# Forward pass of a hybrid transformer with linear, softmax and differential attention

A Trainium2 kernel in Tile, and a series of changes to it. Each change is traced through the code, then its result is given.

The first block works on 272 tokens along the free axis, with segments traced in the sequence that `ORDER` names; `softmax_group` and `linear_group` treat three token groups of 16, 128 and 128. Weights stream through four raw tiles, and `Stream.emit` splits each into a rounded F32R part and a remainder, so that `mm3` and `mm3a` form each product from three matmuls into PSUM. The later stages hold 256 tokens as two tiles of `x`; `boundary` normalises them and returns, for `act_gemm`, a dictionary `at` of callbacks that lay out the second tile. Tile derives the waits from the traced reads and writes, and a slot of a tag passes on when every access of the tile that held it is done.

## The inputs

The reference program's inputs, by name, type and shape:

~~~text
x: float32 [1, 256, 1024]
meta_tokens: float32 [16, 1024]
mix_norm: float32 [2, 1024]
mlp_norm: float32 [2, 1024]
w_mlp_up: float32 [2, 1024, 4096]
w_mlp_down: float32 [2, 4096, 1024]
w_in: float32 [1, 1024, 2624]
hgrn_lb: float32 [1, 512]
hgrn_out_norm: float32 [1, 128]
mla_q_a_norm: float32 [1, 256]
mla_kv_a_norm: float32 [1, 256]
w_q_up: float32 [1, 256, 768]
w_kv_up: float32 [1, 256, 1024]
q_norm: float32 [1, 192]
k_norm: float32 [1, 192]
w_out: float32 [1, 1024, 1024]
pool_w: float32 [1, 4, 256, 256]
pool_scale: float32 [1, 1024]
p_2: float32 [2, 1, 256, 256]
g_pre_mix_2: float32 [2, 1024]
g_post_mix_2: float32 [2, 1024]
g_pre_ffn_2: float32 [2, 1024]
g_post_ffn_2: float32 [2, 1024]
g_pre_ple_2: float32 [2, 1024]
g_post_ple_2: float32 [2, 1024]
w_sc_in_2: float32 [1, 1024, 3072]
w_sc_conv_2: float32 [1, 3, 1024]
w_sc_out_2: float32 [1, 1024, 1024]
g_kv_2: float32 [1024]
w_kv_2: float32 [1024, 2048]
rel_bias_2: float32 [32, 8]
w_q_2: float32 [1, 1024, 1024]
diff_lambda_2: float32 [1, 4, 64]
g_subln_2: float32 [1, 128]
w_o_2: float32 [1, 1024, 1024]
w_ffn_up_2: float32 [2, 1024, 5632]
w_ffn_conv_2: float32 [2, 3, 5632]
w_ffn_down_2: float32 [2, 2816, 1024]
w_ple_gate_2: float32 [2, 1024, 1024]
w_ple_proj_2: float32 [2, 256, 1024]
~~~

## The kernel

This version passes the check below. Parts that the changes do not touch are left out, as marked.

~~~python
from contextlib import ExitStack
import math
import numpy as np
import concourse.bass as bass
import concourse.tile as tile
from concourse import mybir
from concourse._compat import with_exitstack
F32 = mybir.dt.float32
F32R = mybir.dt.float32r
I32 = mybir.dt.int32
AF = mybir.ActivationFunctionType
ALU = mybir.AluOpType
AX = mybir.AxisListType
PSUM = mybir.MemoryType.PSUM if hasattr(mybir, "MemoryType") else bass.MemoryType.PSUM
P = 128
D = 1024
KB = D // P
NM = 16
L = 272
FF = 4096
FF2 = 2816
NF2 = FF2 // P
EPS = 1e-6
NEG = -1.0e30
LAMBDA_INIT = 0.8 - 0.6 * math.exp(-0.3 * 1)
HP = 600
FFN_ORDER = [4, 0, 5, 1, 6, 2, 7, 3] + list(range(8, NF2))
SC_ORDER = (3, 0, 4, 1, 2, 5, 6, 7)
SC_FIRST = ((0, 1), (0, 2), (0, 0), (1, 1), (1, 2), (1, 0), (2, 1), (2, 2))
LEVELS = (32, 16, 8, 4, 2, 1)
def _blk(w, k, m):
    return w[k * P:(k + 1) * P, m * P:(m + 1) * P]
def _swap(w):
    half = w.shape[-1] // 2
    return np.concatenate([w[..., half:], w[..., :half]], axis=-1)
# ... lines 36 to 43 left out
def _up(w, m):
    return np.concatenate([_blk(w, k, m) for k in range(KB)], axis=1)
# ... lines 46 to 53 left out
def _kv_k(w):
    return np.concatenate([_blk(w, k, 2 * h) for h in range(4) for k in range(2)], axis=1)
def _kv_v(w):
    v = np.concatenate([w[:, 256 * h + P:256 * h + 256] for h in range(4)], axis=1)
    return np.concatenate([v[:P], v[P:]], axis=1)
def _rows(w, k):
    return w[k * P:(k + 1) * P]
ORDER = ("L16 cq ckv kr Q0 L32 L8 K0 K1 RK Q1 KR L2 L1 v2 kd RQ v0 vv v3 v1 L4 S0 eb vt S2 st H1 S1 g2 g1 H0 g0 g3").split()
ON_POOL = (5, 7, 9, 11, 12, 13, 16, 23, 25, 28, 29, 30, 31, 32)
SEG_IN = {"cq": ["cq0", "cq1"], "ckv": ["ckv0", "ckv1"], "kr": ["kr"], **{f"{a}{j}": [f"{a}{j}"] for j in range(4) for a in "vg"}}
def weight_plan():
    plan = []
    def add(key, fn):
        plan.append((key, fn))
    def ins(ts):
        for t in ts:
            add(("in", t), lambda a, t=t: _in_tile(a["w_in"][0], t))
    ins([a + str(i) for a in "fq" for i in range(4)])
    for seg in ORDER:
        if seg == "K0":
            add(("kvk", 0), lambda a: _kv_k(a["w_kv_up"][0]))
        elif seg in ("Q0", "Q1"):
            add(("qup", int(seg[1])), lambda a, i=int(seg[1]): _q_up(a["w_q_up"][0], i))
        elif seg == "vv":
            add(("kvv", 0), lambda a: _kv_v(a["w_kv_up"][0]))
        else:
# ... lines 80 to 93 left out
    def proj(i):
        for k in range(2):
            add(("proj", i, k), lambda a, i=i, k=k: _rows(a["w_ple_proj_2"][i], k))
# ... lines 97 to 132 left out
def _fm(v):
    v = np.asarray(v)
    return v.reshape(-1, P).T
COLS = {}
def pack_cols(a):
    out, off = [], 0
    def add(name, m):
        nonlocal off
        m = np.asarray(m)
        COLS[name] = (off, m.shape[1])
        out.append(m)
        off += m.shape[1]
    def rope(g):
        r = g[P:]
        return np.concatenate([_swap(r), r])[:, None]
# ... lines 148 to 164 left out
ROWS = ["g_pre_mix_2", "g_post_mix_2", "g_pre_ffn_2", "g_post_ffn_2", "g_pre_ple_2", "g_post_ple_2"]
def pack_rows(a):
    rows = [np.asarray(a[n])[i] for n in ROWS for i in range(2)] + [np.asarray(a["g_kv_2"])]
    return np.ascontiguousarray(np.stack(rows))
def row_of(name, i=0):
    return 12 if name == "g_kv_2" else 2 * ROWS.index(name) + i
# ... lines 171 to 174 left out
    def add(name, m):
        nonlocal off
        where[name] = (off, m.shape[1])
        parts.append(m.astype(np.float32))
        off += m.shape[1]
# ... lines 180 to 204 left out
CONSTS, CWHERE = const_tables()
NCONST = CONSTS.shape[1] - P
@with_exitstack
def tile_forward(ctx: ExitStack, tc: tile.TileContext, wts, hT_in, pT_in, cols_in, rows_in, gsub_in, lam_in,
                 relb_in, consts_in, hot_in, out, dbg=None, stop=None):
    nc = tc.nc
    V, S, G, T = nc.vector, nc.scalar, nc.gpsimd, nc.tensor
    plan = [k for k, _ in weight_plan()]
    const = ctx.enter_context(tc.tile_pool(name="const", bufs=1, reuse_waits="tile"))
    dram = ctx.enter_context(tc.tile_pool(name="dram", bufs=1, space=bass.MemoryType.DRAM))
    banks = {}
    def psum_pool(stack, name, nmm, nsm, nacc):
        banks["pool"] = stack.enter_context(
            tc.tile_pool(name=name, bufs=1, space=bass.MemoryType.PSUM, reuse_waits="tile"))
        banks["n"] = {"mm": nmm, "sm": nsm, "acc": nacc}
    def ps(name="mm", tag="mm"):
        return banks["pool"].tile([P, 512], F32, tag=tag, name=name, bufs=banks["n"][tag])
    def sm(name="sm"):
        return ps(name, "sm")
    cols = const.tile([P, cols_in.shape[1]], F32, name="cols")
    eye = const.tile([P, P], F32, name="eye")
    eps = const.tile([P, 1], F32, name="eps")
    V.memset(eps, EPS)
    mhalf = const.tile([P, 12], F32, name="mhalf")
    V.memset(mhalf, -0.5)
    def col(name, j=0, n=1):
        o = COLS[name][0] + j
        return cols[:, o:o + n]
    rawp = ctx.enter_context(tc.tile_pool(name="rawp", bufs=4))
    splitA = ctx.enter_context(tc.tile_pool(name="splitA", bufs=5))
    FIRST = 2
    class Stream:
# ... lines 237 to 245 left out
        def widen(self, pool):
            self.wide, self.first, self.limit, self.ahead = pool, self.limit, len(plan), 6
        def load(self, upto):
            while self.loaded < min(upto, self.limit):
                n = self.loaded
                src = self.raw[n] = rawp.tile([P, 1024], F32, tag="raw", name="raw")
                for c in self.cuts.get(n, (slice(0, 1024),)):
                    nc.sync.dma_start(src[:, c], wts[n][:, c])
                    self.between(c.stop)
                self.loaded += 1
        def emit(self, upto):
            while self.done < min(upto, self.limit, self.cap):
                n = self.done
                self.load(n + 1)
                src = self.raw.pop(n)
                pool = splitA if self.wide is None or (n - self.first) % 8 >= 3 else self.wide
                hi = pool.tile([P, 1024], F32R, tag="hi", name="hi")
                lo = pool.tile([P, 1024], F32R, tag="lo", name="lo")
                for c in self.cuts.get(n, (slice(0, 1024),)):
                    S.activation(hi[:, c], src[:, c], AF.Copy)
                    (G if n in ON_POOL else V).tensor_tensor(lo[:, c], src[:, c], hi[:, c].bitcast(F32), ALU.subtract)
                self.parts[n] = (hi, lo)
                self.done += 1
            if self.wide is not None:
                self.load(self.done + 4)
        def get(self, *key):
            n = self.used
            assert plan[n] == key, (plan[n], key)
            self.used += 1
            self.emit(n + 1 + self.ahead)
            return self.parts.pop(n)
    ws = Stream()
    def mm3(o, wh, wl, xh, xl, start, stop):
        T.matmul(o, wh, xh, start=start, stop=False)
        T.matmul(o, wh, xl, start=False, stop=False)
        T.matmul(o, wl, xh, start=False, stop=stop)
    def mm3a(o, xh, xl, wh, wl, start, stop):
        T.matmul(o, xh, wh, start=start, stop=False)
        T.matmul(o, xh, wl, start=False, stop=False)
        return T.matmul(o, xl, wh, start=False, stop=stop)
    def split(hi, lo, src, eng=V):
        ins = S.activation(hi, src, AF.Copy)
        return ins, eng.tensor_tensor(lo, src, hi.bitcast(F32), ALU.subtract)
    TG = ((0, NM), (NM, NM + P), (NM + P, L))
    blk1 = ExitStack()
    main1 = blk1.enter_context(tc.tile_pool(name="main1", bufs=1, reuse_waits="tile"))
    h = main1.tile([P, KB, L], F32, name="h")
    uh = main1.tile([P, KB, L], F32R, name="uh")
    ul = main1.tile([P, KB, L], F32R, name="ul")
    R2 = main1.tile([P, L], F32, name="R2")
# ... lines 296 to 306 left out
    ctabp = mixs.enter_context(tc.tile_pool(name="ctab", bufs=1, reuse_waits="tile"))
    ctab = ctabp.tile([P, NCONST], F32, name="ctab")
    nc.sync.dma_start(ctab, consts_in[:, 0:NCONST])
    V.tensor_copy(eye, ctab[:, CWHERE["eye"][0]:CWHERE["eye"][0] + P])
    def ct(name):
        o, n = CWHERE[name]
        return ctab[:, o:o + n]
    ones = const.tile([P, P], F32, name="ones")
    V.memset(ones, 1.0)
    zero = const.tile([P, 1], F32, name="zero")
    V.memset(zero, 0.0)
    def rstd_exp(o, src, n):
        S.activation(o, src, AF.Ln, bias=eps, scale=1.0 / n)
        S.activation(o, o, AF.Exp, scale=-0.5)
    mx = mixs.enter_context(tc.tile_pool(name="mx", bufs=1, reuse_waits="tile"))
    def T4(name, dt=F32):
        return mx.tile([P, 4 * L], dt, tag="T4", name=name, bufs=13)
    def row1(name, tag="row", bufs=4):
        return mx.tile([P, L], F32, tag=tag, name=name, bufs=bufs)
    def row(name):
        return rowp.tile([P, L], F32, tag="row", name=name, bufs=4)
    rowp = mx
    def v4(t):
        return t.rearrange("p (h t) -> p h t", h=4)
    def hs(t, j, n=1):
        return t[:, j * L:(j + n) * L]
    def hg_split(m, gname, t0=0):
        S.activation(uh[:, m, t0:], h[:, m, t0:], AF.Copy, scale=col(gname, m))
        V.scalar_tensor_tensor(ul[:, m, t0:], h[:, m, t0:], col(gname, m), uh[:, m, t0:].bitcast(F32), ALU.mult, ALU.subtract)
# ... lines 336 to 342 left out
    def in_gemm(t):
        wh, wl = ws.get("in", t)
        o = ps("z" + t, "sm" if t[0] == "f" else "mm")
        for k in range(KB):
            mm3(o[:, :L], wh[:, k * P:(k + 1) * P], wl[:, k * P:(k + 1) * P], uh[:, k, :], ul[:, k, :], k == 0, k == KB - 1)
        return o[:, :L]
# ... lines 349 to 356 left out
    r0 = mx.tile([P, L], F32, name="r0")
    rstd_exp(r0, pss[:, :L], D)
    def in_tile(t, dst):
        V.tensor_tensor(dst, in_gemm(t), r0, ALU.mult)
    lbw = mx.tile([P, 4], F32, name="lbw")
    lbs = mx.tile([P, 4], F32, name="lbs")
    lb = mx.tile([P, 4], F32, name="lb")
    l1m = mx.tile([P, 4], F32, name="l1m")
# ... lines 365 to 372 left out
    for pair in range(2):
        F, A, E, B_ = (hs(t, 2 * pair, 2) for t in (kT, Ab, Eg, b))
# ... lines 375 to 394 left out
    att = [mx.tile([n, 4, n], F32, name=f"att{i}") for i, n in enumerate((NM, P, P))]
    def att_level(kt, qt, m, groups):
        for gi in groups:
            a0, a1 = TG[gi]
            n = a1 - a0
            w = n if m == 0 else n // 2
            def right(t):
                return t if m == 0 else t.rearrange("p (b g) -> p b g", g=2 * m)[:, :, m:2 * m]
# ... lines 403 to 414 left out
    def level(m):
        X = T4("X")
        QK = T4("QK")
        if m >= 16:
            def parts(t):
                w = v4(t)[:, :, NM:L].rearrange("p h (n g) -> p h n g", g=2 * m)
                return w[:, :, :, 0:m], w[:, :, :, m:2 * m], w[:, :, :, m - 1:m]
        else:
            def parts(t):
                w = t.rearrange("p (n g) -> p n g", g=2 * m)
                return w[:, :, 0:m], w[:, :, m:2 * m], w[:, :, m - 1:m]
        bl, br, bm = parts(b)
        bm = bm.to_broadcast(list(br.shape))
        xl, xr, _ = parts(X)
        V.tensor_tensor(xr, br, bm, ALU.subtract)
        V.tensor_tensor(xl, bm, bl, ALU.subtract)
        if m >= 16:
            S.activation(v4(X)[:, :, NM:L], v4(X)[:, :, NM:L], AF.Exp)
        else:
            S.activation(X, X, AF.Exp)
        G.tensor_tensor(parts(QK)[1], parts(q)[1], xr, ALU.mult)
        V.tensor_tensor(parts(QK)[0], parts(kT)[0], xl, ALU.mult)
        att_level(QK, QK, m, (1, 2) if m >= 16 else (0, 1, 2))
# ... lines 438 to 440 left out
    def latent(name, gname):
        cz = T4("cz")
        sq = hs(cz, 2, 2)
        for j in range(2):
            in_tile(f"{name}{j}", hs(cz, j))
            S.activation(hs(sq, j), hs(cz, j), AF.Square)
        pss = sm("pss")
        for j in range(2):
            T.matmul(pss[:, :L], ones, hs(sq, j), start=(j == 0), stop=(j == 1))
        r = row1("rlat")
        rstd_exp(r, pss[:, :L], 256)
        hl = T4(name, F32R).rearrange("p (a k t) -> p a k t", a=2, k=2)
        hi, lo = hl[:, 0], hl[:, 1]
        for j in range(2):
            V.scalar_tensor_tensor(hs(cz, j), hs(cz, j), col(gname, j), r, ALU.mult, ALU.mult)
        split(hi.rearrange("p k t -> p (k t)"), lo.rearrange("p k t -> p (k t)"), hs(cz, 0, 2))
        lat[name] = (hi, lo)
    krs = mx.tile([P, L], F32, name="krs")
    krr = mx.tile([P, L], F32, name="krr")
    def rotary_key():
        in_tile("kr", krz)
        S.activation(krs, krz, AF.Square)
        V.scalar_tensor_tensor(krm, krz, col("kr"), ct("cs"), ALU.mult, ALU.mult)
        pf = sm("pf")
        T.matmul(pf[:, :L], ct("fold"), krm, start=True, stop=True)
        S.activation(krr, pf[:, :L], AF.Copy)
    vT, sg = T4("vT"), T4("sg")
    for t in (vT, sg):
        G.memset(t[:, 0:1], 0.0)
    QN, QR, KN, KR, RK, RQ = [], [], [], [], [], []
    rqk = mx.tile([P, 24], F32, name="rqk")
    def heads_rstd(sq, scale, bias, c0):
        pq = sm("prq")
        for hd in range(4):
            for gi, (a0, a1) in enumerate(TG):
                c = 3 * hd + gi
                T.matmul(pq[:, c:c + 1], sq[:, hd * L + a0:hd * L + a0 + P], ones[:, 0:1], start=True, stop=True)
        r = rqk[:, c0:c0 + 12]
        V.tensor_scalar(r, pq[:, 0:12], scale, bias, ALU.mult, ALU.add)
        G.tensor_tensor(r, r, mhalf, ALU.pow)
        return [r[:, 3 * hd:3 * hd + 3] for hd in range(4)]
    def key_heads(i):
        ch, cl = lat["ckv"]
        if i == 0:
            lat["wk"] = ws.get("kvk", 0)
            lat["sqk"] = T4("sqk")
        wkh, wkl = lat["wk"]
        sqk = lat["sqk"]
        for hd in (2 * i, 2 * i + 1):
            o = sm("pk")[:, :L]
            for k in range(2):
                s0 = (hd * 2 + k) * P
                mm3(o, wkh[:, s0:s0 + P], wkl[:, s0:s0 + P], ch[:, k, :], cl[:, k, :], k == 0, k == 1)
            S.activation(hs(sqk, hd), o, AF.Square)
            G.tensor_tensor(hs(sqk, hd)[64:P], hs(sqk, hd)[64:P], krs[64:P], ALU.add)
            t = row1("KN", f"KN{hd}", 1)
            S.activation(t, o, AF.Copy, scale=col("kn"))
            KN.append(t)
    def query_heads(i):
        qh, ql = lat["cq"]
        if i == 0:
            lat["sqq"] = T4("sqq")
        sqq = lat["sqq"]
        wh, wl = ws.get("qup", i)
        for hd in (2 * i, 2 * i + 1):
            o2 = [sm("pqn")[:, :L], sm("pqr")[:, :L]]
            for part in range(2):
                for k in range(2):
                    s0 = ((hd % 2) * 4 + part * 2 + k) * P
                    mm3(o2[part], wh[:, s0:s0 + P], wl[:, s0:s0 + P], qh[:, k, :], ql[:, k, :], k == 0, k == 1)
            sqr = row1("sqr", "sqh", 2)
            S.activation(hs(sqq, hd), o2[0], AF.Square)
            S.activation(sqr, o2[1], AF.Square)
            G.tensor_tensor(hs(sqq, hd)[64:P], hs(sqq, hd)[64:P], sqr[64:P], ALU.add)
            t = row1("QN", f"QN{hd}", 1)
            S.activation(t, o2[0], AF.Copy, scale=col("qn"))
            QN.append(t)
            qm = row1("qm")
            V.scalar_tensor_tensor(qm, o2[1], col("qr"), ct("cs"), ALU.mult, ALU.mult)
            pf = sm("pf")
            T.matmul(pf[:, :L], ct("fold"), qm, start=True, stop=True)
            t = mx.tile([P, L], F32, name=f"QR{hd}")
            S.activation(t, pf[:, :L], AF.Copy)
            QR.append(t)
    def scaled_keys():
        for hd in range(4):
            pr = sm("prk")
            for gi, (a0, a1) in enumerate(TG):
                n = a1 - a0
                T.matmul(pr[:, a0:a1], RK[hd][:, gi:gi + 1].to_broadcast([P, P]), eye[:, 0:n], start=True, stop=True)
            V.tensor_tensor(KN[hd], pr[:, :L], KN[hd], ALU.mult)
            t = mx.tile([P, L], F32, name=f"KR{hd}")
            V.tensor_tensor(t, pr[:, :L], krr, ALU.mult)
            KR.append(t)
    vatt = []
    def values():
        ch, cl = lat["ckv"]
        wvh, wvl = ws.get("kvv", 0)
        for gi, (a0, a1) in enumerate(TG):
            o = sm("pvv")
            for k in range(2):
                mm3a(o, ch[:, k, a0:a0 + P], cl[:, k, a0:a0 + P], wvh[:, k * 512:(k + 1) * 512], wvl[:, k * 512:(k + 1) * 512],
                     k == 0, k == 1)
            t = mx.tile([P, 512], F32, name=f"vatt{gi}")
            S.activation(t, o, AF.Copy)
            vatt.append(t)
    ptm = mx.tile([P, 512], F32, name="ptm")
    G.memset(ptm, 0.0)
    def softmax_group(gi):
        a0, a1 = TG[gi]
        n = a1 - a0
        heads = range(4)
        pr = T4("pr")
        prv = pr[0:n].rearrange("p (h t) -> p h t", h=4)[:, :, 0:a1]
        mxv = mx.tile([n, 4], F32, tag="mxv", name="mxv", bufs=2)
        smv = mx.tile([n, 4], F32, tag="smv", name="smv", bufs=2)
        for hd in heads:
            sv = sm("psc")[0:n, 0:a1]
            T.matmul(sv, QN[hd][:, a0:a1], KN[hd][:, 0:a1], start=True, stop=False)
            T.matmul(sv, QR[hd][:, a0:a1], KR[hd][:, 0:a1], start=False, stop=True)
            if gi:
                V.memset(sv[0:64, a1 - 64:a1], NEG)
            V.tensor_reduce(mxv[:, hd:hd + 1], sv, AX.X, ALU.max)
            V.tensor_scalar(prv[:, hd, :], sv, mxv[:, hd:hd + 1], RQ[hd][0:n, gi:gi + 1], ALU.subtract, ALU.mult)
            S.activation(prv[:, hd, :], prv[:, hd, :], AF.Exp, accum_out=smv[:, hd:hd + 1])
        V.reciprocal(smv, smv)
        yield
        ptb = T4("ptb")
        for hd in heads:
            V.tensor_scalar(prv[:, hd, :], prv[:, hd, :], smv[:, hd:hd + 1], None, ALU.mult)
            pt = sm("ptr")
            for ki in range(gi + 1):
                k0 = TG[ki][0]
                kn = P if gi else NM
                T.transpose(pt[0:kn, ki * P:ki * P + n], prv[:, hd, k0:k0 + kn], eye[0:n, 0:n])
            S.activation(ptm[0:NM, hd * P:hd * P + n], pt[0:NM, 0:n], AF.Copy)
            if gi:
                (V.tensor_copy if hd % 2 else (lambda o, i: S.activation(o, i, AF.Copy)))(ptb[:, hd * L:hd * L + gi * P], pt[:, P:P + gi * P])
        yield
        for pair in range(2):
            po = sm("po")
            for j in range(2):
                hd = 2 * pair + j
                for ki in range(gi + 1):
                    rhs = ptm[:, hd * P:hd * P + n] if ki == 0 else ptb[:, hd * L + (ki - 1) * P:hd * L + ki * P]
                    T.matmul(po[:, j * n:(j + 1) * n], vatt[ki][:, hd * P:(hd + 1) * P], rhs, start=(ki == 0), stop=(ki == gi))
            eh, el = (v4(e)[:, 2 * pair:2 * pair + 2, a0:a1] for e in ea[1])
            ins, _ = split(eh, el, po[:, 0:2 * n].rearrange("p (h t) -> p h t", h=2))
        yield ins
    def to_tokens(src, name):
        res = []
        for gi, (a0, a1) in enumerate(TG):
            n = a1 - a0
            pt = sm("pt")
            for j in range(4):
                T.transpose(pt[0:n, j * P:(j + 1) * P], src[:, j * L + a0:j * L + a1], eye)
            d = mx.tile([n, 512], F32, name=f"{name}{gi}")
            S.activation(d, pt[0:n, :], AF.Copy)
            res.append(d)
        return res
    tok = {}
    eb, kd, qe = T4("eb"), T4("kd"), T4("qe")
    elast = mx.tile([P, 4, 4], F32, name="elast")
    def decay():
        S.activation(eb, b, AF.Exp)
        G.tensor_tensor(qe, q, eb, ALU.mult)
        V.tensor_copy(elast.unsqueeze(3), v4(eb)[:, :, NM:L].rearrange("p h (n g) -> p h n g", g=64)[:, :, :, 63:64])
    def decayed_keys():
        bm, br = v4(b)[:, :, 0:NM], v4(b)[:, :, NM:L].rearrange("p h (n g) -> p h n g", g=64)
        V.tensor_tensor(v4(kd)[:, :, 0:NM], bm[:, :, NM - 1:NM].to_broadcast([P, 4, NM]), bm, ALU.subtract)
        V.tensor_tensor(v4(kd)[:, :, NM:L].rearrange("p h (n g) -> p h n g", g=64),
                        br[:, :, :, 63:64].to_broadcast([P, 4, 4, 64]), br, ALU.subtract)
        S.activation(kd, kd, AF.Exp)
        G.tensor_tensor(kd, kd, kT, ALU.mult)
        tok["k"] = to_tokens(kd, "ktok")
    states = [None]
    def state(gi, p0, cn):
        pst = sm("pst")
        for hd in range(4):
            T.matmul(pst[:, hd * P:(hd + 1) * P], tok["k"][gi][p0:p0 + cn, hd * P:(hd + 1) * P],
                     tok["v"][gi][p0:p0 + cn, hd * P:(hd + 1) * P], start=True, stop=True)
        st = states[-1]
        ns = mx.tile([P, 512], F32, tag="st", name="st", bufs=3)
        if st is None:
            S.activation(ns, pst, AF.Copy)
        else:
            for hd in range(4):
                V.scalar_tensor_tensor(ns[:, hd * P:(hd + 1) * P], st[:, hd * P:(hd + 1) * P],
                                       elast[:, hd, len(states) - 2:len(states) - 1], pst[:, hd * P:(hd + 1) * P],
                                       ALU.mult, ALU.add)
        states.append(ns)
    def all_states():
        for c in ((0, 0, NM), (1, 0, 64), (1, 64, 64), (2, 0, 64)):
            state(*c)
    on = T4("on")
    def linear_group(gi):
        a0, a1 = TG[gi]
        n = a1 - a0
        po = sm("poh")
        pv = po[:, 0:4 * n]
        ovs = pv.rearrange("p (h t) -> p h t", h=4)
        for hd in range(4):
            T.matmul(ovs[:, hd, :], tok["v"][gi][:, hd * P:(hd + 1) * P], att[gi][:, hd, :], start=True, stop=(gi == 0))
            if gi:
                for ci in range(2):
                    c0 = a0 + 64 * ci
                    T.matmul(ovs[:, hd, ci * 64:ci * 64 + 64], states[2 * gi - 1 + ci][:, hd * P:(hd + 1) * P],
                             qe[:, hd * L + c0:hd * L + c0 + 64], start=False, stop=(ci == 1))
        t = on[:, 4 * a0:4 * a1]
        S.activation(t, pv, AF.Square)
        yield
        pss = sm("pss")
        T.matmul(pss[:, 0:4 * n], ones, t, start=True, stop=True)
        rstd_exp(t, pss[:, 0:4 * n], P)
        V.scalar_tensor_tensor(t, pv, col("onorm"), t, ALU.mult, ALU.mult)
        yield
    ea = [None, (T4("eah", F32R), T4("eal", F32R))]
    soft = {}
    def run(gen):
        for _ in gen:
            pass
    def scores_2():
        soft[2] = softmax_group(2)
        next(soft[2])
    seg = {"cq": lambda: latent("cq", "qa"), "ckv": lambda: latent("ckv", "kva"), "kr": rotary_key,
           "KR": scaled_keys, "RK": lambda: RK.extend(heads_rstd(lat["sqk"], 1.0 / 192, EPS, 12)), "RQ": lambda: RQ.extend(heads_rstd(lat["sqq"], 1.0, 192.0 * EPS, 0)),
           "vv": values, "vt": lambda: tok.update(v=to_tokens(vT, "vtok")), "eb": decay, "kd": decayed_keys, "st": all_states, "S2": scores_2}
    for i in range(2):
        seg[f"K{i}"] = lambda i=i: key_heads(i)
        seg[f"Q{i}"] = lambda i=i: query_heads(i)
        seg[f"S{i}"] = lambda i=i: run(softmax_group(i))
        seg[f"H{i}"] = lambda i=i: run(linear_group(i))
    for name in ORDER:
        if name[0] == "L":
            level(int(name[1:]))
        elif name[0] in "vg" and name[1:].isdigit():
            in_tile(name, hs(vT if name[0] == "v" else sg, int(name[1:])))
        else:
            seg[name]()
    lin = linear_group(2)
    next(lin)
    next(soft[2])
    next(lin)
    done = next(soft[2])
    with tc.issue_after(done.ins):
        silu = S.activation(sg, sg, AF.Silu)
    with tc.issue_after(silu.ins):
        S.preload_act_table_set("natural_log_exp_and_others")
    ea[0] = (T4("ebh", F32R), T4("ebl", F32R))
    for gi, (a0, a1) in enumerate(TG):
        rv = on[:, 4 * a0:4 * a1].rearrange("p (h t) -> p h t", h=4)
        V.tensor_tensor(rv, rv, v4(sg)[:, :, a0:a1], ALU.mult)
        split(v4(ea[0][0])[:, :, a0:a1], v4(ea[0][1])[:, :, a0:a1], rv)
    class SumSq:
        def __init__(self, t0, tag="mm"):
            self.o = ps("pssq", tag)
            self.t0, self.n = t0, 0
        def add(self, m):
            if self.n == 0:
                sq = self.sum = rowp.tile([P, L], F32, tag="sqsum", name="sqsum", bufs=1)
# ... lines 701 to 707 left out
        def total(self):
            for i, t in enumerate((self.sum, self.sq)):
                T.matmul(self.o[:, self.t0:L], ones, t[:, self.t0:], start=i == 0, stop=i == 1)
            return self.o[:, :L]
# ... lines 712 to 746 left out
    splitB = ctx.enter_context(tc.tile_pool(name="splitB", bufs=3, side="right", reuse_waits="tile"))
    ws.widen(splitB)
    xp = ctx.enter_context(tc.tile_pool(name="xp", bufs=1, side="right", reuse_waits="tile"))
    x = [xp.tile([P, D], F32, name=f"x{t}") for t in range(2)]
    def gain(name, i=0):
        g = xp.tile([P, D], F32, tag="gain", name="gain", bufs=2)
        nc.sync.dma_start(g, rows_in[row_of(name, i)].partition_broadcast(P))
        return g
    tmp1 = blk1.enter_context(tc.tile_pool(name="tmp1", bufs=1, reuse_waits="tile"))
    rowp = tmp1
    def open_hidden(name):
        st = ExitStack()
        pool = st.enter_context(tc.tile_pool(name=name, bufs=1, reuse_waits="tile"))
        return st, [[pool.tile([P, 8, L], F32R, name=f"a{c}{i}") for i in range(4)] for c in "hl"]
    hid, (ah, al) = open_hidden("hid0")
    def relu_sq(o, m, t0):
        t = tmp1.tile([P, L], F32, tag="rl", name="rl", bufs=3)
        S.activation(t[:, t0:], o[:, t0:L], AF.Relu)
        S.activation(t[:, t0:], t[:, t0:], AF.Square)
        split(ah[m // 8][:, m % 8, t0:], al[m // 8][:, m % 8, t0:], t[:, t0:])
    def up_gemm(i, m, t0):
        wh, wl = ws.get(f"up{i}", m)
        o = ps("pup")
        for k in range(KB):
            mm3(o[:, t0:L], wh[:, k * P:(k + 1) * P], wl[:, k * P:(k + 1) * P], uh[:, k, t0:], ul[:, k, t0:], k == 0, k == KB - 1)
        relu_sq(o, m, t0)
    def split_p(raw, parts):
        split(parts[:, 0:512], parts[:, 512:1024], raw)
        return [parts[:, 512 * j:512 * j + 512].rearrange("p (k t) -> p k t", k=2) for j in range(2)]
    biasD = dram.tile([KB, 384], F32, name="biasD")
    def bias_rows():
        relb = xp.tile([33, KB], F32, name="relb")
        V.memset(relb[32:33, :], NEG)
        nc.gpsimd.dma_start(relb[0:32, :], relb_in)
        hot = tmp1.tile([33, 384], F32, tag="hot", name="hot", bufs=1)
# ... lines 782 to 784 left out
        evec = tmp1.tile([KB, 384], F32, tag="hot", name="evec", bufs=1)
        S.activation(evec, pe[0:KB, 0:384], AF.Copy)
        nc.gpsimd.dma_start(biasD, evec)
    nlam = xp.tile([P, 1], F32, name="nlam")
    def minus_lambda():
        lv = xp.tile([1, 256], F32, name="lv")
        nc.gpsimd.dma_start(lv, lam_in)
        lp = xp.tile([1, 2, 64], F32, name="lp")
        lvv = lv.rearrange("p (a b c) -> p a b c", a=2, b=2)
        V.tensor_tensor(lp, lvv[:, :, 0, :], lvv[:, :, 1, :], ALU.mult)
        ls = xp.tile([1, 2], F32, name="ls")
        V.tensor_reduce(ls, lp, AX.X, ALU.add)
        S.activation(ls, ls, AF.Exp)
        l1 = xp.tile([1, 2], F32, name="l1")
# ... lines 799 to 813 left out
    praw = xp.tile([P, D], F32, tag="gain", name="pin", bufs=2)
    for i in range(2):
        nc.gpsimd.dma_start(praw[:, i * 512:(i + 1) * 512], pT_in[i].rearrange("p k t -> p (k t)"))
    p0 = split_p(praw[:, 0:512], xp.tile([P, D], F32R, tag="gain", name="pin", bufs=2))
    ss = None
    for m in range(KB):
# ... lines 820 to 825 left out
        t = tmp1.tile([P, L], F32, tag="rl", name="dn", bufs=3)
# ... lines 827 to 838 left out
    biasT = dram.tile([P, KB, 256], F32, name="biasT")
    pool_st = ExitStack()
    tmp2 = pool_st.enter_context(tc.tile_pool(name="tmp2", bufs=1, reuse_waits="tile"))
    def bias_tables():
        anti = tmp2.tile([P, P], F32, name="anti")
        nc.gpsimd.dma_start(anti, consts_in[:, NCONST:NCONST + P])
        for i in range(4):
            hank = tmp2.tile([P, 2, 256], F32, tag="hank", name="hank", bufs=4)
# ... lines 847 to 849 left out
            bsb = tmp2.tile([P, 512], F32, tag="bsb", name="bsb", bufs=2)
# ... lines 851 to 854 left out
    def windows(g, eng):
        win, w = zs[g], 1
        while w < 2 << g:
            nw = tmp2.tile([P, 2, L], F32, tag=f"wp{g // 2}", name="wp", bufs=4)
# ... lines 859 to 863 left out
    for g in (2, 3, 0, 1):
        wh, wl = wp[g // 2]
        z = zs[g] = tmp2.tile([P, 2, L], F32, name=f"zp{g}")
# ... lines 867 to 873 left out
        if r1 is None:
            r1 = tmp2.tile([P, L], F32, name="rp")
# ... lines 876 to 881 left out
    prj = [[dram.tile([P, D], F32, name=f"prj{i}{t}") for t in range(2)] for i in range(2)]
# ... lines 883 to 892 left out
    pes = [tmp2.tile([P, 512], F32, name=f"pe{n}") for n in range(8)]
    proj(0, *p0, pes[0:4])
    p1 = split_p(praw[:, 512:1024], tmp2.tile([P, D], F32R, name="p1"))
# ... lines 896 to 924 left out
    r2t = [tmp1.tile([P, 1], F32, name=f"r2t{t}") for t in range(2)]
    po = ps("pst1")
    for m in range(KB):
        sq = row("sqh")
        S.activation(sq[:, NM:], h[:, m, NM:], AF.Square)
        if m == 0:
            ssum = tmp1.tile([P, L], F32, name="ssum")
# ... lines 932 to 938 left out
    marks = []
    def act_gemm(key, nk, xh, xl, tail, mid=lambda: None, last=False, bound=True, at={}):
        acc = [[ps(f"acc{t}", "acc") for _ in range(2)] for t in range(2)]
        held = {}
        if bound:
            ws.cap = ws.used + nk + 8 - tail
        def one(t, k, ns=(0, 1)):
            wh, wl = held[k]
            for n in ns:
                ins = mm3a(acc[t][n], xh(k, t), xl(k, t), wh[:, n * 512:(n + 1) * 512],
                           wl[:, n * 512:(n + 1) * 512], k == 0, k == nk - 1)
            return ins
# ... lines 951 to 975 left out
    def halves(src):
        return src if isinstance(src, list) else [src[:, n] for n in H2]
    x01 = [xp.tile([P, 1], F32, name=f"x01{t}") for t in range(2)]
    for t in range(2):
        V.tensor_copy(x01[t], r2t[t])
    def fin_mlp(t, then):
        for i, n in enumerate(H2):
            V.scalar_tensor_tensor(x[t][:, n], acc[t][i], x01[t], x[t][:, n], ALU.mult, ALU.add)
            then(i)
# ... lines 985 to 987 left out
    def dump():
        for t in range(2):
            nc.sync.dma_start(dbg[t * P:(t + 1) * P, :], x[t])
# ... lines 991 to 994 left out
    t2 = ctx.enter_context(tc.tile_pool(name="t2", bufs=1, reuse_waits="tile"))
    up_ = ctx.enter_context(tc.tile_pool(name="u2", bufs=1, reuse_waits="tile"))
    def big(name):
        return t2.tile([P, D], F32, tag="xn", name=name, bufs=4)
    def row_rstd(src, between=lambda ins: None):
        s = t2.tile([P, 4], F32, tag="ss", name="ss", bufs=4)
        junk = t2.tile([P, 512], mybir.dt.bfloat16, tag="junk", name="junk", bufs=1)
        for i, v in enumerate(halves(src)):
            square = S.activation(junk, v, AF.Square, accum_out=s[:, i:i + 1])
            if i == 0:
                between(square)
        V.tensor_scalar(s[:, 2:3], s[:, 0:1], 1.0 / D, EPS, ALU.mult, ALU.add)
        V.scalar_tensor_tensor(s[:, 3:4], s[:, 1:2], 1.0 / D, s[:, 2:3], ALU.mult, ALU.add)
        r = t2.tile([P, 1], F32, tag="rs", name="rs", bufs=8)
        G.tensor_tensor(r, s[:, 3:4], mhalf[:, 0:1], ALU.pow)
        return r, square
    def new_u(name):
        return (up_.tile([P, KB, 256], F32R, tag="uh", name=name + "h", bufs=1),
                up_.tile([P, KB, 256], F32R, tag="ul", name=name + "l", bufs=1))
    def features_of(u, t, i, xn):
        pt = ps("ptf")
        for k in range(4):
            T.transpose(pt[:, k * P:(k + 1) * P], xn[:, (4 * i + k) * P:(4 * i + k + 1) * P], eye)
        pv = pt.rearrange("p (k t) -> p k t", k=4)
        with tc.high_priority(offset=HP):
            return split(u[0][:, 4 * i:4 * i + 4, t * P:(t + 1) * P], u[1][:, 4 * i:4 * i + 4, t * P:(t + 1) * P], pv)
    def normed(t, g, r=None):
        xn = big("xn")
        for n in H2:
            if r is None:
                V.tensor_tensor(xn[:, n], x[t][:, n], g[:, n], ALU.mult)
            else:
                V.scalar_tensor_tensor(xn[:, n], x[t][:, n], r, g[:, n], ALU.mult, ALU.mult)
        return xn
    def lay_out(u, xns):
        for t in range(2):
            for i in range(2):
                features_of(u, t, i, xns[t])
# ... lines 1033 to 1041 left out
    def post_fin(acc, g):
        def fin(t, then):
            return post_norm(acc[t], t, g, then)
        fin.lead = 3
        return fin
    def boundary(fin, u, g):
        rr, xns = [], {}
        def scaled(t):
            def then(i):
                if i == 0:
                    xns[t] = big("xn")
                V.tensor_tensor(xns[t][:, H2[i]], x[t][:, H2[i]], g[:, H2[i]], ALU.mult)
            return then
        for t in range(2):
            with ExitStack() as order:
                if t == 1:
                    for ins in laid:
                        order.enter_context(tc.issue_after(ins.ins))
                with tc.high_priority(offset=HP):
                    square = fin(t, scaled(t))
            def prepare(n, ins):
                with ExitStack() as order:
                    if ins is not None:
                        order.enter_context(tc.issue_after(ins.ins))
                    ws.emit(ws.used + n)
            if t == 0:
                ws.cap = len(plan)
                prepare(fin.lead + 8 - len(marks), square)
                with tc.high_priority(offset=HP), tc.issue_after(marks[fin.lead].ins):
                    laid = [features_of(u, 0, i, xns[0]) for i in range(2)][1]
                prepare(5, laid[0])
            else:
                prepare(8, square)
            rr.append(row_rstd(x[t])[0])
        return rr, {fin.lead + 1 + i: lambda i=i: features_of(u, 1, i, xns[1]) for i in range(2)}
    def half(a, t):
        return a[:, :, t * P:(t + 1) * P]
    def ws_tile(key, u, o):
        wh, wl = ws.get(*key)
        for k in range(KB):
            mm3(o, wh[:, k * P:(k + 1) * P], wl[:, k * P:(k + 1) * P], u[0][:, k, :], u[1][:, k, :], k == 0, k == KB - 1)
        return o
    def first_tiles(key, ux, rr, at, u, g):
        xns = []
        at[6] = lambda: xns.extend(normed(t, g, rr[t]) for t in range(2))
        def mid():
            lay_out(u, xns)
        acc = act_gemm(key, KB, lambda k, t: half(ux[0], t)[:, k], lambda k, t: half(ux[1], t)[:, k], KB, mid, bound=False, at=at)
        tok = []
        for t in range(2):
            y = big("ft")
# ... lines 1093 to 1095 left out
        def block(n):
            o = ps("pfb", "acc")[:, 0:256]
            for t in range(2):
                T.transpose(o[:, t * P:(t + 1) * P], tok[t][:, n * P:(n + 1) * P], eye)
            return o
        return block
    def conv(dst, src, names, j):
        S.activation(dst, src, AF.Copy, scale=col(names + "2", j))
        V.scalar_tensor_tensor(dst[:, 1:], src[:, 0:255], col(names + "1", j), dst[:, 1:], ALU.mult, ALU.add)
        V.scalar_tensor_tensor(dst[:, 2:], src[:, 0:254], col(names + "0", j), dst[:, 2:], ALU.mult, ALU.add)
    def short_conv(fin):
        g = gain("g_pre_mix_2", 0)
        hs = ExitStack()
        hp = hs.enter_context(tc.tile_pool(name="hidc", bufs=1, reuse_waits="tile"))
        sh = hp.tile([P, KB, 256], F32R, name="sh")
        sl = hp.tile([P, KB, 256], F32R, name="sl")
        rr, at = boundary(fin, (sh, sl), g)
        gp = gain("g_post_mix_2", 0)
        def tail(j, pc, pu, pb):
            gc = t2.tile([P, 256], F32, tag="f1", name="gc", bufs=3)
            S.activation(gc, pc, AF.Copy)
            V.tensor_tensor(gc, pu, gc, ALU.mult)
            y = t2.tile([P, 256], F32, tag="f2", name="y", bufs=3)
# ... lines 1119 to 1134 left out
    def conv_ffn(i, fin):
        g = gain("g_pre_ffn_2", i)
        hs = ExitStack()
        hp = hs.enter_context(tc.tile_pool(name="hidf", bufs=1, reuse_waits="tile"))
        fa = [hp.tile([P, NF2 - KB, 256], F32R, name="fa" + c) for c in "hl"]
        ux = [hp.tile([P, KB, 256], F32R, name="fb" + c) for c in "hl"]
        def fpart(c, f):
            return fa[c][:, f, :] if f < NF2 - KB else ux[c][:, f - (NF2 - KB), :]
        rr, at = boundary(fin, ux, g)
        gp = gain("g_post_ffn_2", i)
        def gate_tail(f, pg):
            a = t2.tile([P, 256], F32, tag="f1", name="a", bufs=3)
            conv(a, pg, f"fc{i}_", f)
            S.activation(a, a, AF.Silu)
            return a
        def up_tail(f, pu, a):
            c = t2.tile([P, 256], F32, tag="f2", name="c", bufs=3)
            conv(c, pu, f"fc{i}_", NF2 + f)
            G.tensor_tensor(c, c, a, ALU.mult)
            split(fpart(0, f), fpart(1, f), c, G)
# ... lines 1155 to 1163 left out
    def ple(i, fin):
        g = gain("g_pre_ple_2", i)
        hs = ExitStack()
        hp = hs.enter_context(tc.tile_pool(name="pjp", bufs=1, reuse_waits="tile"))
        u = [hp.tile([P, KB, 256], F32R, name="pl" + c) for c in "hl"]
# ... lines 1169 to 1171 left out
        for t in range(2):
            w = hp.tile([P, D], F32, name=f"pj{t}")
            nc.sync.dma_start(w, prj[i][t])
            pj.append(w)
        acc = act_gemm(("pleg", i), KB, lambda k, t: half(u[0], t)[:, k], lambda k, t: half(u[1], t)[:, k], KB, last=i == 1, at=at)
        def done(t, then):
            s = big("sgm")
            for i, n in enumerate(H2):
# ... lines 1180 to 1184 left out
            return square
        done.lead = 4
        return done
    def diff_attention(fin):
        gkv = gain("g_kv_2")
        gq = gain("g_pre_mix_2", 1)
        u = new_u("kv")
        rr, at = boundary(fin, u, gkv)
        att_s = ExitStack()
        ap_ = att_s.enter_context(tc.tile_pool(name="attp", bufs=1, reuse_waits="tile"))
        uo = (ap_.tile([P, KB, 256], F32R, name="uoh"), ap_.tile([P, KB, 256], F32R, name="uol"))
        uq = (ap_.tile([P, KB, 256], F32R, name="uqh"), ap_.tile([P, KB, 256], F32R, name="uql"))
        Rb = ap_.tile([P, 256], F32, name="Rb")
        xqs = []
        at[7] = lambda: xqs.extend(normed(t, gq) for t in range(2))
        def queries():
            lay_out(uq, xqs)
            pr = ps("prr")
            for t in range(2):
                T.matmul(pr[:, t * P:(t + 1) * P], rr[t].to_broadcast([P, P]), eye, start=True, stop=True)
            S.activation(Rb, pr[:, 0:256], AF.Copy)
        rq = [ap_.tile([P, 1], F32, name=f"rq{t}") for t in range(2)]
        for t in range(2):
            V.tensor_scalar(rq[t], rr[t], 0.125, None, ALU.mult)
        gs = ap_.tile([P, P], F32, name="gs")
        nc.gpsimd.dma_start(gs, gsub_in[0].partition_broadcast(P))
        V.tensor_scalar(gs, gs, 1.0 - LAMBDA_INIT, None, ALU.mult)
        acc = act_gemm(("wv",), KB, lambda k, t: half(u[0], t)[:, k], lambda k, t: half(u[1], t)[:, k], KB, queries, bound=False, at=at)
        vk = [ap_.tile([P, D], F32, name=f"vk{t}") for t in range(2)]
        for t in range(2):
            for i, n in enumerate(H2):
                S.activation(vk[t][:, n], acc[t][i], AF.Copy, scale=rr[t])
        gp = gain("g_post_mix_2", 1)
        kts, qts, ats, pos, ons = {}, {}, {}, {}, {}
        def kq(key, hd, uu, store, tag):
            o = ws_tile((key, hd), uu, ps("pkq")[:, 0:256])
            d = ap_.tile([P, 256], F32, tag=tag, name=tag, bufs=3)
# ... lines 1222 to 1226 left out
        def softmax(hd):
            kt, qt = kts.pop(hd), qts.pop(hd)
            biasb = ap_.tile([P, 256], F32, tag="biasb", name="biasb", bufs=2)
            nc.sync.dma_start(biasb, biasT[:, hd, :])
            for t in range(2):
# ... lines 1232 to 1236 left out
                lg = ap_.tile([P, 2 * n], F32, tag=f"lg{t}", name="lg", bufs=4 - t)
# ... lines 1238 to 1240 left out
                mv = ap_.tile([P, 2], F32, tag="mv", name="mv", bufs=4)
                V.tensor_reduce(mv, lgv, AX.X, ALU.max, negate=True)
                sm = ap_.tile([P, 2], F32, tag="sm", name="sm", bufs=4)
# ... lines 1244 to 1250 left out
        def pv(hd):
# ... lines 1252 to 1257 left out
            ptb = ap_.tile([P, 384], F32, tag="ptb", name="ptb2", bufs=2)
# ... lines 1259 to 1262 left out
        def subln(pair):
            po = pos.pop(pair).rearrange("p (a d) -> p a d", a=4)
            sq = ap_.tile([P, 4, P], F32, tag="sq4", name="sq4", bufs=1)
            S.activation(sq, po, AF.Square)
            s4 = ap_.tile([P, 4], F32, tag="s4", name="s4", bufs=2)
# ... lines 1268 to 1270 left out
            on = ap_.tile([P, 4, P], F32, tag="on", name="on", bufs=1)
# ... lines 1272 to 1326 left out
def kernel(**inputs):
# ... lines 1328 to 1332 left out
    aps = {n: nc.dram_tensor(n, v.shape, mybir.dt.from_np(v.dtype), kind="ExternalInput").ap() for n, v in arrays.items()}
    out = nc.dram_tensor("out_0_dram", (256, D), F32, kind="ExternalOutput").ap()
# ... lines 1335 to 1339 left out
~~~

## The check

Each version is built for the chip and then run in the instruction-level simulator with its race detector on. The run must end, and the outputs must be finite and agree with the reference within bounds. A version can fail by a data race (a PSUM bank conflict among them), a semaphore race, a deadlock, NaN or inf, wrong values, a read of memory that it has not written, or a refusal by the build. The simulator fills memory that was never written with NaN and refuses most reads of bytes that still belong to an earlier tile. Tile gives a tile its slot at its first write; tiles of one tag take their slots in the order in which the code first writes them, while other ready work may be reordered; a deadlock over slots is found when the kernel is built.

## Change 1, to the kernel above

~~~diff
--- before.py
+++ after.py
@@ -1196,7 +1196,7 @@
         uq = (ap_.tile([P, KB, 256], F32R, name="uqh"), ap_.tile([P, KB, 256], F32R, name="uql"))
         Rb = ap_.tile([P, 256], F32, name="Rb")
         xqs = []
-        at[7] = lambda: xqs.extend(normed(t, gq) for t in range(2))
+        at[6] = lambda: xqs.extend(normed(t, gq) for t in range(2))
         def queries():
             lay_out(uq, xqs)
             pr = ps("prr")
~~~

The change moves the callback in diff_attention that builds xqs with normed from key 7 of at to key 6. Two things are to be checked: whether the xn tag has slots for the two xqs tiles at the earlier step, and whether key 6 is unused in the dictionary that boundary returns for the fin given here, so that every features_of call on u still runs.

`big` gives the tag `xn` four slots. Up to the callback the code first writes `sgm`, `y` and `xns[0]`, then `sgm`, `y` and `xns[1]`. `s` is local to `done` and `y` to `post_norm`, and both `features_of(u, 0, i, xns[0])` calls are traced in `boundary`. At step 6 only `xns[1]` and the two `xqs` tiles can have accesses to come, three of four slots, so the tag suffices.

`diff_attention` takes the mix gains of index 1, so its `fin` is the `done` that `ple` returned for index 0, with `done.lead = 4`. `boundary` therefore returns keys 5 and 6. `at[6] = lambda: ...` replaces the entry for `i=1`, and `features_of(u, 1, 1, xns[1])` is never called.

That call alone writes blocks 4 to 7, tokens 128 to 255, of `kvh` and `kvl`. The `wv` `act_gemm` reads `half(u[0], 1)[:, k]` for all eight `k`, and `mm3a` takes `xh` first. Tag `uh` has `bufs=1`, so from `k` = 4 the matmul reads bytes of `kvh` left by the slot's earlier holder, which the simulator refuses; a chip would multiply stale data.

Verdict: it reads memory that it has not written, or goes out of bounds.

Result: the version read memory that it had not written, or went out of bounds.

~~~text
RuntimeError: Attempt to read data for sbuf tensor kvh_9640 (id: 1233) accessed memory that's potentially conflicting with
  - ffh_7438 (line 1012, id: 961)
~~~

## Change 2, to the kernel above

This one passes the check and is taken as given; a later change starts from it.

~~~diff
--- before.py
+++ after.py
@@ -58,8 +58,8 @@
     return np.concatenate([v[:P], v[P:]], axis=1)
 def _rows(w, k):
     return w[k * P:(k + 1) * P]
-ORDER = ("L16 cq ckv kr Q0 L32 L8 K0 K1 RK Q1 KR L2 L1 v2 kd RQ v0 vv v3 v1 L4 S0 eb vt S2 st H1 S1 g2 g1 H0 g0 g3").split()
-ON_POOL = (5, 7, 9, 11, 12, 13, 16, 23, 25, 28, 29, 30, 31, 32)
+ORDER = ("L16 cq ckv kr Q0 L32 L8 K0 K1 RK KR v2 v0 Q1 L2 kd RQ kt vv v1 v3 L1 L4 S0a eb vt st S0b S2a H1a S1a H1b S1b H0a g0 g1 S1c H2a H0b g2 g3 S2b H2b S0c S2c").split()
+ON_POOL = (4, 7, 8, 12, 13, 16, 23, 24, 25, 29, 31, 32, 33)
 SEG_IN = {"cq": ["cq0", "cq1"], "ckv": ["ckv0", "ckv1"], "kr": ["kr"], **{f"{a}{j}": [f"{a}{j}"] for j in range(4) for a in "vg"}}
 def weight_plan():
     plan = []
@@ -544,12 +544,14 @@
             t = mx.tile([P, 512], F32, name=f"vatt{gi}")
             S.activation(t, o, AF.Copy)
             vatt.append(t)
-    ptm = mx.tile([P, 512], F32, name="ptm")
-    G.memset(ptm, 0.0)
+    ptms = [mx.tile([P, 4 * n], F32, name=f"ptm{n}_{i}") for i, n in enumerate((NM, P, P))]
+    for t in ptms:
+        G.memset(t, 0.0)
     def softmax_group(gi):
         a0, a1 = TG[gi]
         n = a1 - a0
         heads = range(4)
+        ptm = ptms[gi]
         pr = T4("pr")
         prv = pr[0:n].rearrange("p (h t) -> p h t", h=4)[:, :, 0:a1]
         mxv = mx.tile([n, 4], F32, tag="mxv", name="mxv", bufs=2)
@@ -573,7 +575,7 @@
                 k0 = TG[ki][0]
                 kn = P if gi else NM
                 T.transpose(pt[0:kn, ki * P:ki * P + n], prv[:, hd, k0:k0 + kn], eye[0:n, 0:n])
-            S.activation(ptm[0:NM, hd * P:hd * P + n], pt[0:NM, 0:n], AF.Copy)
+            S.activation(ptm[0:NM, hd * n:(hd + 1) * n], pt[0:NM, 0:n], AF.Copy)
             if gi:
                 (V.tensor_copy if hd % 2 else (lambda o, i: S.activation(o, i, AF.Copy)))(ptb[:, hd * L:hd * L + gi * P], pt[:, P:P + gi * P])
         yield
@@ -582,7 +584,7 @@
             for j in range(2):
                 hd = 2 * pair + j
                 for ki in range(gi + 1):
-                    rhs = ptm[:, hd * P:hd * P + n] if ki == 0 else ptb[:, hd * L + (ki - 1) * P:hd * L + ki * P]
+                    rhs = ptm[:, hd * n:(hd + 1) * n] if ki == 0 else ptb[:, hd * L + (ki - 1) * P:hd * L + ki * P]
                     T.matmul(po[:, j * n:(j + 1) * n], vatt[ki][:, hd * P:(hd + 1) * P], rhs, start=(ki == 0), stop=(ki == gi))
             eh, el = (v4(e)[:, 2 * pair:2 * pair + 2, a0:a1] for e in ea[1])
             ins, _ = split(eh, el, po[:, 0:2 * n].rearrange("p (h t) -> p h t", h=2))
@@ -655,33 +657,29 @@
         V.scalar_tensor_tensor(t, pv, col("onorm"), t, ALU.mult, ALU.mult)
         yield
     ea = [None, (T4("eah", F32R), T4("eal", F32R))]
-    soft = {}
-    def run(gen):
-        for _ in gen:
-            pass
-    def scores_2():
-        soft[2] = softmax_group(2)
-        next(soft[2])
+    steps = {}
+    def step(kind, i):
+        if (kind, i) not in steps:
+            steps[kind, i] = softmax_group(i) if kind == "S" else linear_group(i)
+        return next(steps[kind, i])
     seg = {"cq": lambda: latent("cq", "qa"), "ckv": lambda: latent("ckv", "kva"), "kr": rotary_key,
            "KR": scaled_keys, "RK": lambda: RK.extend(heads_rstd(lat["sqk"], 1.0 / 192, EPS, 12)), "RQ": lambda: RQ.extend(heads_rstd(lat["sqq"], 1.0, 192.0 * EPS, 0)),
-           "vv": values, "vt": lambda: tok.update(v=to_tokens(vT, "vtok")), "eb": decay, "kd": decayed_keys, "st": all_states, "S2": scores_2}
+           "vv": values, "vt": lambda: tok.update(v=to_tokens(vT, "vtok")), "eb": decay, "kd": decayed_keys, "st": all_states,
+           "kt": lambda: tok.update(k=to_tokens(kd, "ktok"))}
     for i in range(2):
         seg[f"K{i}"] = lambda i=i: key_heads(i)
         seg[f"Q{i}"] = lambda i=i: query_heads(i)
-        seg[f"S{i}"] = lambda i=i: run(softmax_group(i))
-        seg[f"H{i}"] = lambda i=i: run(linear_group(i))
+    done = None
     for name in ORDER:
         if name[0] == "L":
             level(int(name[1:]))
         elif name[0] in "vg" and name[1:].isdigit():
             in_tile(name, hs(vT if name[0] == "v" else sg, int(name[1:])))
+        elif name[0] in "SH":
+            got = step(name[0], int(name[1]))
+            done = got if name == "S2c" else done
         else:
             seg[name]()
-    lin = linear_group(2)
-    next(lin)
-    next(soft[2])
-    next(lin)
-    done = next(soft[2])
     with tc.issue_after(done.ins):
         silu = S.activation(sg, sg, AF.Silu)
     with tc.issue_after(silu.ins):
~~~

## Change 3, to the kernel above

~~~diff
--- before.py
+++ after.py
@@ -266,8 +266,8 @@
                     (G if n in ON_POOL else V).tensor_tensor(lo[:, c], src[:, c], hi[:, c].bitcast(F32), ALU.subtract)
                 self.parts[n] = (hi, lo)
                 self.done += 1
-            if self.wide is not None:
-                self.load(self.done + 4)
+            if self.cap < len(plan):
+                self.load(min(upto, self.done + 4))
         def get(self, *key):
             n = self.used
             assert plan[n] == key, (plan[n], key)
@@ -1196,7 +1196,7 @@
         uq = (ap_.tile([P, KB, 256], F32R, name="uqh"), ap_.tile([P, KB, 256], F32R, name="uql"))
         Rb = ap_.tile([P, 256], F32, name="Rb")
         xqs = []
-        at[7] = lambda: xqs.extend(normed(t, gq) for t in range(2))
+        at[6] = lambda: xqs.extend(normed(t, gq) for t in range(2))
         def queries():
             lay_out(uq, xqs)
             pr = ps("prr")
~~~

The change makes Stream.emit load ahead when cap is below len(plan), bounded by upto, and moves the xqs callback in diff_attention from at[7] to at[6]. Two things are to be checked: whether the loads ahead of done always fit the four raw slots, and whether boundary leaves key 6 unused for this fin, so that all of u is written before act_gemm reads it.

`rawp` has `bufs=4`. The new line calls `self.load(min(upto, self.done + 4))`, so it never takes `loaded` more than four past `done`; the loop's own `self.load(n + 1)` asks for one. `emit` traces both readers of a raw tile before it raises `done`, so a fifth tile waits only for readers already traced. The four slots suffice.

`diff_attention` uses the mix gains of index 1, so its `fin` is the `done` that `ple` returned for index 0, with `done.lead = 4`. The comprehension in `boundary` runs over `fin.lead + 1 + i`, giving keys 5 and 6. Assigning `at[6]` discards the entry for `i=1`.

The lost call is `features_of(u, 1, 1, xns[1])`, the only writer of `u[0][:, 4:8, 128:256]` and the same part of `u[1]`. The `wv` `act_gemm` takes `half(u[0], 1)[:, k]` for `k` up to 7. From `k` = 4 it reads parts of `kvh` that nothing wrote; tag `uh` has one slot, so they are its earlier holder's bytes. The simulator refuses the read, and a chip would use stale operands.

Verdict: it reads memory that it has not written, or goes out of bounds.

Result: the version read memory that it had not written, or went out of bounds.

~~~text
RuntimeError: Attempt to read data for sbuf tensor kvh_9640 (id: 1233) accessed memory that's potentially conflicting with
  - ffh_7430 (line 1012, id: 957)
~~~

## Change 4, on top of change 2

~~~diff
--- before.py
+++ after.py
@@ -58,7 +58,7 @@
     return np.concatenate([v[:P], v[P:]], axis=1)
 def _rows(w, k):
     return w[k * P:(k + 1) * P]
-ORDER = ("L16 cq ckv kr Q0 L32 L8 K0 K1 RK KR v2 v0 Q1 L2 kd RQ kt vv v1 v3 L1 L4 S0a eb vt st S0b S2a H1a S1a H1b S1b H0a g0 g1 S1c H2a H0b g2 g3 S2b H2b S0c S2c").split()
+ORDER = ("L16 cq ckv kr Q0 F0 L32 L8 K0 K1 RK v2 v0 v1 KR Q1 L2 v3 F1 vv kd RQ kt L1 L4 S0a eb vt st S0b S2a H1a S1a H1b S1b H0a g0 g1 S1c H2a H0b g2 g3 S2b H2b S0c S2c").split()
 ON_POOL = (4, 7, 8, 12, 13, 16, 23, 24, 25, 29, 31, 32, 33)
 SEG_IN = {"cq": ["cq0", "cq1"], "ckv": ["ckv0", "ckv1"], "kr": ["kr"], **{f"{a}{j}": [f"{a}{j}"] for j in range(4) for a in "vg"}}
 def weight_plan():
@@ -275,10 +275,11 @@
             self.emit(n + 1 + self.ahead)
             return self.parts.pop(n)
     ws = Stream()
+    last = [None]
     def mm3(o, wh, wl, xh, xl, start, stop):
         T.matmul(o, wh, xh, start=start, stop=False)
         T.matmul(o, wh, xl, start=False, stop=False)
-        T.matmul(o, wl, xh, start=False, stop=stop)
+        last[0] = T.matmul(o, wl, xh, start=False, stop=stop)
     def mm3a(o, xh, xl, wh, wl, start, stop):
         T.matmul(o, xh, wh, start=start, stop=False)
         T.matmul(o, xh, wl, start=False, stop=False)
@@ -468,6 +469,7 @@
     for t in (vT, sg):
         G.memset(t[:, 0:1], 0.0)
     QN, QR, KN, KR, RK, RQ = [], [], [], [], [], []
+    rotated = []
     rqk = mx.tile([P, 24], F32, name="rqk")
     def heads_rstd(sq, scale, bias, c0):
         pq = sm("prq")
@@ -517,17 +519,22 @@
             QN.append(t)
             qm = row1("qm")
             V.scalar_tensor_tensor(qm, o2[1], col("qr"), ct("cs"), ALU.mult, ALU.mult)
+            rotated.append(qm)
+    def fold_queries(i):
+        for hd in (2 * i, 2 * i + 1):
             pf = sm("pf")
-            T.matmul(pf[:, :L], ct("fold"), qm, start=True, stop=True)
+            T.matmul(pf[:, :L], ct("fold"), rotated[hd], start=True, stop=True)
             t = mx.tile([P, L], F32, name=f"QR{hd}")
             S.activation(t, pf[:, :L], AF.Copy)
             QR.append(t)
     def scaled_keys():
+        before = last[0].ins
         for hd in range(4):
             pr = sm("prk")
             for gi, (a0, a1) in enumerate(TG):
                 n = a1 - a0
-                T.matmul(pr[:, a0:a1], RK[hd][:, gi:gi + 1].to_broadcast([P, P]), eye[:, 0:n], start=True, stop=True)
+                with tc.issue_after(before):
+                    T.matmul(pr[:, a0:a1], RK[hd][:, gi:gi + 1].to_broadcast([P, P]), eye[:, 0:n], start=True, stop=True)
             V.tensor_tensor(KN[hd], pr[:, :L], KN[hd], ALU.mult)
             t = mx.tile([P, L], F32, name=f"KR{hd}")
             V.tensor_tensor(t, pr[:, :L], krr, ALU.mult)
@@ -544,14 +551,12 @@
             t = mx.tile([P, 512], F32, name=f"vatt{gi}")
             S.activation(t, o, AF.Copy)
             vatt.append(t)
-    ptms = [mx.tile([P, 4 * n], F32, name=f"ptm{n}_{i}") for i, n in enumerate((NM, P, P))]
-    for t in ptms:
-        G.memset(t, 0.0)
+    ptm = mx.tile([P, 512], F32, name="ptm")
+    G.memset(ptm, 0.0)
     def softmax_group(gi):
         a0, a1 = TG[gi]
         n = a1 - a0
         heads = range(4)
-        ptm = ptms[gi]
         pr = T4("pr")
         prv = pr[0:n].rearrange("p (h t) -> p h t", h=4)[:, :, 0:a1]
         mxv = mx.tile([n, 4], F32, tag="mxv", name="mxv", bufs=2)
@@ -575,7 +580,7 @@
                 k0 = TG[ki][0]
                 kn = P if gi else NM
                 T.transpose(pt[0:kn, ki * P:ki * P + n], prv[:, hd, k0:k0 + kn], eye[0:n, 0:n])
-            S.activation(ptm[0:NM, hd * n:(hd + 1) * n], pt[0:NM, 0:n], AF.Copy)
+            S.activation(ptm[0:NM, hd * P:hd * P + n], pt[0:NM, 0:n], AF.Copy)
             if gi:
                 (V.tensor_copy if hd % 2 else (lambda o, i: S.activation(o, i, AF.Copy)))(ptb[:, hd * L:hd * L + gi * P], pt[:, P:P + gi * P])
         yield
@@ -614,7 +619,6 @@
                         br[:, :, :, 63:64].to_broadcast([P, 4, 4, 64]), br, ALU.subtract)
         S.activation(kd, kd, AF.Exp)
         G.tensor_tensor(kd, kd, kT, ALU.mult)
-        tok["k"] = to_tokens(kd, "ktok")
     states = [None]
     def state(gi, p0, cn):
         pst = sm("pst")
@@ -669,6 +673,7 @@
     for i in range(2):
         seg[f"K{i}"] = lambda i=i: key_heads(i)
         seg[f"Q{i}"] = lambda i=i: query_heads(i)
+        seg[f"F{i}"] = lambda i=i: fold_queries(i)
     done = None
     for name in ORDER:
         if name[0] == "L":
~~~

The change moves the query folds into F0 and F1, orders scaled_keys' matmuls after the last mm3, drops the ktok call in decayed_keys, and returns to one shared ptm. Two things are to be checked: whether each qm in rotated keeps its row slot until fold_queries reads it, and whether each group's last step reads from ptm what its own second step wrote, under this ORDER.

`query_heads` appends two `qm` tiles per call, from the tag `row` with four slots. F0 follows Q0 directly, and between Q1 and F1 stand only L2 and v3, for which no printed line writes a `row` tile. `rotated[hd]` thus has a held slot and the right head at each fold: Q0 appends indices 0 and 1, Q1 appends 2 and 3.

One `ptm` of 512 columns now serves all three groups. A second step writes `ptm[0:NM, hd * P:hd * P + n]`, and a third step still reads `ptm[:, hd * n:(hd + 1) * n]`, the same columns where `n` is 128. `ORDER` has S0b, S1b, S1c, S2b, S0c, S2c. S1c follows S1b with no write between, and S2c reads what S2b wrote.

S0c is different. Its `n` is 16, so it reads columns `hd * 16` to `hd * 16 + 15`, while S0b wrote from `hd * P`. S1b and then S2b have overwritten columns 0 to 63 in rows 0 to 15, so for every head its matmul takes group 2's weights of head 0. Tile orders S0c's read after S2b's write as traced, so no race arises. The split then puts wrong attention for tokens 0 to 15 into `ea[1]`, all four heads. The tiles of `windows` span all `L` tokens, so later lines can carry this to the 256 that are output.

Verdict: it gives wrong values.

Result: the version gave wrong values.

~~~text
output 0 (1, 256, 1024): relative error 5.523e-02 (under 2e-2 is asked for); farthest at (0, 29, 441): 23.17841148376465 for 180.11080932617188
~~~
